# A change to a kernel

A Trainium2 kernel in raw Bass. Each change is traced through the code before it is run; then its result is given, and at the end why.

## The inputs

From the reference program:

~~~python
D_MODEL = 1024
BATCH = 1
SEQ = 512
DEPTH = 2
N_MIXERS = 2
N_ATTN_LAYERS = (DEPTH + 1) // 2
N_RWKV_LAYERS = DEPTH // 2
HEAD_DIM = 64
N_HEADS = D_MODEL // HEAD_DIM
N_META = 16
BLOCK = 128
D_FF = ((-(-8 * D_MODEL // 3)) + 255) // 256 * 256
DECAY_LORA = max(32, int(round(1.8 * D_MODEL ** 0.5 / 32)) * 32)
AAA_LORA = max(32, int(round(1.8 * D_MODEL ** 0.5 / 32)) * 32)
MV_LORA = max(32, int(round(1.3 * D_MODEL ** 0.5 / 32)) * 32)
GATE_LORA = max(32, int(round(0.6 * D_MODEL ** 0.8 / 32)) * 32)
RMS_EPS = 1e-6
GN_EPS = 64e-5
L2_EPS = 1e-12
kernel_name = 'hybrid_stickbreak_rwkv7_block'
_drawn_inputs = setup_inputs
def setup_inputs(seed: int = 0) -> dict:
    key = jax.random.key(seed)
    ks = jax.random.split(key, 32)
    D, H, N, F = D_MODEL, N_HEADS, HEAD_DIM, D_FF
    NA, NR = N_ATTN_LAYERS, N_RWKV_LAYERS
    def nrm(k, shape, scale):
        return jax.random.normal(k, shape, jnp.float32) * scale
    return {
        'x': nrm(ks[0], (BATCH, SEQ, D), 1.0),
        'meta_tokens': nrm(ks[1], (N_META, D), 1.0),
        'attn_norm': 1.0 + nrm(ks[2], (NA, D), 0.05),
        'w_qkv': nrm(ks[3], (NA, D, 3 * D), D ** -0.5),
        'w_o_attn': nrm(ks[4], (NA, D, D), D ** -0.5),
        'rwkv_norm': 1.0 + nrm(ks[5], (NR, D), 0.05),
        'rwkv_mu': jax.random.uniform(ks[6], (NR, 6, D), jnp.float32),
        'w_rkv': nrm(ks[7], (NR, 3, D, D), D ** -0.5),
        'w_o_rwkv': nrm(ks[8], (NR, D, D), D ** -0.5),
        'w0': jax.random.uniform(ks[9], (NR, D), jnp.float32, minval=-6.5, maxval=-1.5),
        'w1': nrm(ks[10], (NR, D, DECAY_LORA), D ** -0.5),
        'w2': nrm(ks[11], (NR, DECAY_LORA, D), DECAY_LORA ** -0.5),
        'a0': nrm(ks[12], (NR, D), 0.1),
        'a1': nrm(ks[13], (NR, D, AAA_LORA), D ** -0.5),
        'a2': nrm(ks[14], (NR, AAA_LORA, D), AAA_LORA ** -0.5),
        'v0': 1.0 + nrm(ks[15], (NR, D), 0.1),
        'v1': nrm(ks[16], (NR, D, MV_LORA), D ** -0.5),
        'v2': nrm(ks[17], (NR, MV_LORA, D), MV_LORA ** -0.5),
        'g1': nrm(ks[18], (NR, D, GATE_LORA), D ** -0.5),
        'g2': nrm(ks[19], (NR, GATE_LORA, D), GATE_LORA ** -0.5),
        'k_k': 0.85 + nrm(ks[20], (NR, D), 0.05),
        'k_a': 1.0 + nrm(ks[21], (NR, D), 0.05),
        'r_k': nrm(ks[22], (NR, H, N), 0.1),
        'ln_x_w': 1.0 + nrm(ks[23], (NR, D), 0.05),
        'ln_x_b': nrm(ks[24], (NR, D), 0.01),
        'ffn_norm': 1.0 + nrm(ks[25], (DEPTH, D), 0.05),
        'w_ffn_in': nrm(ks[26], (DEPTH, D, 2 * F), D ** -0.5),
        'w_ffn_out': nrm(ks[27], (DEPTH, F, D), F ** -0.5),
        'final_norm': 1.0 + nrm(ks[28], (D,), 0.05),
    }
def setup_inputs(seed=0):
    import zlib
    import numpy as np
    out = dict(_drawn_inputs(seed))
    spreads = {}
    factors = {'w1': 2.951,
     'w2': 2.902,
     'a0': 3.776,
     'v0': 72.452,
     'k_k': 2.712,
     'ln_x_w': 2.853,
     'ln_x_b': 8.0,
     'v1': 2.739,
     'v2': 2.753}
    for name, (base, spread) in spreads.items():
        noise = np.random.default_rng([zlib.crc32(name.encode()), seed]).standard_normal(out[name].shape)
        drawn = base * np.exp(spread * noise) if base else spread * noise
        out[name] = jnp.asarray(drawn.astype(out[name].dtype))
    for name, factor in factors.items():
        out[name] = (out[name] * factor).astype(out[name].dtype)
    return out
~~~

## The kernel

This version passes the check below. Parts that the changes do not touch are left out, as marked.

~~~python
import math
import concourse.bass as bass
from concourse import mybir
from concourse.alu_op_type import AluOpType as ALU
from contextlib import ExitStack
F32 = mybir.dt.float32
F32R = mybir.dt.float32r
ACT = mybir.ActivationFunctionType
ds = bass.ds
P = 128
D = 1024
T = 528
META = 16
SEQ = T - META
KT = D // P
HALF = T // 2
# ... lines 17 to 24 left out
GROUPS = SEQ // P
C = 64
# ... lines 27 to 34 left out
INPUTS = ['x', 'meta_tokens', 'attn_norm', 'w_qkv', 'w_o_attn', 'rwkv_norm', 'rwkv_mu', 'w_rkv', 'w_o_rwkv',
          'w0', 'w1', 'w2', 'a0', 'a1', 'a2', 'v0', 'v1', 'v2', 'g1', 'g2', 'k_k', 'k_a', 'r_k', 'ln_x_w', 'ln_x_b',
          'ffn_norm', 'w_ffn_in', 'w_ffn_out', 'final_norm']
VECTORS = [('attn_norm', 0), ('rwkv_norm', 0), ('mu', 0), ('mu', 1), ('mu', 2), ('mu', 3), ('mu', 4), ('mu', 5),
# ... lines 39 to 46 left out
def flat(ap):
    return ap.rearrange("p a b -> p (a b)")
def setup(nc, d, ctx):
# ... lines 50 to 56 left out
    k.res = k.sb("res", [P, KT, T])
# ... lines 58 to 64 left out
    k.ident = k.sb("ident", [P, P])
    k.ones = k.sb("ones", [P, P])
    k.vec = k.sb("vec", [P, len(VECTORS), KT])
    k.rstd = k.sb("rstd", [P, T])
    k.eps = k.sb("eps", [P, 3])
    k.psg = ctx.enter_context(nc.psum_tensor("psg", [P, 4, 512], F32))
    k.psx = ctx.enter_context(nc.psum_tensor("psx", [P, 4, 512], F32))
# ... lines 72 to 79 left out
    k.x_hi, k.x_lo = (k.sb(n, [P, KT, T], F32R) for n in ("x_hi", "x_lo"))
# ... lines 81 to 84 left out
def vcol(k, name, which=0):
    n = VECTORS.index((name, which))
    return lambda m: k.vec[:, n, ds(m, 1)]
def load_unit(k, sp, j, src, kt):
    rows, _, cols = src.shape
    sp.dma_start(k.raw[j][0:rows, 0:kt, 0:cols], src).then_inc(k.raw_loaded[j].h, 16)
# ... lines 91 to 95 left out
class Gemm:
    def __init__(self, src, kt, bodies, fresh=False):
        self.src, self.kt, self.bodies = src, kt, bodies
        self.fresh = fresh
def gemm_sync(k, sp, g, nxt):
    def load_body(i, at, stage):
        for j in range(2):
            sp.wait_ge(k.lo_ready[j].h, k.bodies + i + 1)
            load_unit(k, sp, j, stage.src(at, j), stage.kt)
# ... lines 105 to 109 left out
def halves(k, j):
    return k.psg[:, 2 * j:2 * j + 2, 0:k.half]
def begin_at(k, t0):
    k.t0, k.half = t0, (T - t0) // 2
def as_halves(ap):
    return ap.rearrange("p o (a b) -> p (o a) b", a=2)
def live(k, ap, m):
    return as_halves(ap[:, ds(m, 1), k.t0:T])
PIECES = [(0, 0, 512, 0, META), (1, 0, 400, 1, 128), (1, 400, 32, 0, 0), (2, 0, 272, 2, 256), (2, 272, 144, 3, 384),
          (2, 416, 16, 4, 512)]
BANK_AT = [0, 512, 944]
SCORES = 1376
# ... lines 122 to 127 stand in the diff
    return slice(BANK_AT[bank] + col + skip, BANK_AT[bank] + col + width)
class Attention:
    def __init__(self, k, d, nxt):
        self.k, self.d, self.nxt = k, d, nxt
# ... lines 132 to 143 stand in the diff
        k = self.k
        b = State()
        area = Area(k.nc, k.high_base, SBUF_END)
        b.o_hi, b.o_lo = (area.tile(f"o_{n}", [P, KT, T], F32R) for n in ("hi", "lo"))
        b.o_end = area.at
        b.tok = area.tile("tok", [P, 5, D])
        b.rows = area.tile("rows", [P, 2, P])
        b.sq = [area.tile(f"x_sq{q}", [P, T]) for q in range(2)]
        b.acc = area.tile("x_acc", [P, T])
# ... lines 153 to 158 left out
        b.att = b.rest
        self.b = b
        return b
    def banks(self, i):
        k = self.k
        if i == 0:
            return k.psg[:, 0, 0:HALF], k.psg[:, 1, 0:HALF]
        return k.psg[:, 3, 0:HALF], k.psx[:, 3, 0:HALF]
    def scores(self, hp, which):
# ... lines 168 to 190 stand in the diff
        sp.wait_ge(self.v_saved.h, 16 * PAIRS)
    def scalar(self, act):
        k, d, b, nc = self.k, self.d, self.b, self.k.nc
        gain = vcol(k, 'attn_norm')
        for n, (name, which) in enumerate(VECTORS):
            src = d['rwkv_mu'][0] if name == 'mu' else d[name]
            if name == 'final_norm':
                src = src.rearrange("(a f) -> a f", a=1)
            if name == 'r_k':
# ... lines 200 to 210 stand in the diff
            if m >= 2:
                act.wait_ge(self.acc_r.h, m - 1)
            nc.scalar.activation(b.sq[m % 2][:], k.res[:, m, :], ACT.Square).then_inc(self.sq_r.h, 1)
        unit_hi(k, act, 2, KT)
        act.wait_ge(self.sum_d.h, 1)
        nc.scalar.activation(k.rstd[:].rearrange("p (a b) -> p a b", a=2), k.psx[:, 0:2, 0:HALF], ACT.Ln, scale=1.0 / D,
                             bias=k.eps[:, 0:1]).then_inc(self.rs_r.h, 1)
        act.wait_ge(self.rs_r.h, 1)
        nc.scalar.activation(k.rstd[:], k.rstd[:], ACT.Exp, scale=-0.5).then_inc(self.rs_r.h, 1)
        def exponent(p, hp, which):
            n = 4 * p + 2 * hp + which
            act.wait_ge(self.clip_r.h, n + 1)
            part = self.part(b.rest[hp], which)
            nc.scalar.activation(part, part, ACT.Exp).then_inc(self.exp_r.h, 1)
        def logarithm(p, hp, which):
            n = 4 * p + 2 * hp + which
            act.wait_ge(self.exp_r.h, n + 1)
            part = self.part(b.rest[hp], which)
            nc.scalar.activation(part, part, ACT.Ln, bias=k.eps[:, 1:2]).then_inc(self.ln_r.h, 1)
        def rest_high(p, hp, which):
            n = 4 * p + 2 * hp + which
# ... lines 232 to 234 left out
            nc.scalar.activation(self.part(b.rest_hi[hp], which), self.part(b.rest[hp], which), ACT.Copy)\
                .then_inc(self.rhi_r.h, 1)
        def attend(p, hp):
            act.wait_ge(self.later_d.h, 2 * p + hp + 1)
            for which in range(2):
                nc.scalar.activation(self.part(b.att[hp], which), self.scores(hp, which), ACT.Exp).then_inc(self.att_r.h, 1)
        for p in range(PAIRS):
# ... lines 242 to 258 left out
            if not last:
                unit_hi(k, act, 3 * p + 5, KT)
            act.wait_ge(self.out_d.h, p + 1)
            nc.scalar.activation(b.o_hi[:, p, META:T], k.psg[:, 0, :], ACT.Copy)
            nc.scalar.activation(b.o_hi[:, p, 0:META], k.psg[:, 1, 0:META], ACT.Copy).then_inc(self.ohi_r.h, 1)
    def part(self, t, which):
        banks, width, cols = NEAR[which]
        return t[:, cols].rearrange("p (a b) -> p a b", b=width)
# ... lines 267 to 278 stand in the diff
                                           ALU.subtract).then_inc(self.xl_r.h, 1)
        def evict(i, c):
            cols = slice(c * HALF, c * HALF + HALF)
            ps = self.banks(i)[c]
            if c == 0:
                dve.wait_ge(self.half_d.h, i + 1)
            else:
                dve.wait_ge(k.unit_done[i % 2].h, i // 2 + 1)
            freed = self.half_r if c == 0 else k.psum_free[i % 2]
            p, which = i // 3, i % 3
            if which == 0:
                nc.vector.scalar_tensor_tensor(b.q[:, cols], ps, HD ** -0.5, k.rstd[:, cols], ALU.mult,
                                               ALU.mult).then_inc(freed.h, 1)
            elif which == 1:
# ... lines 293 to 297 left out
        def clip(p, hp, which):
            if which == 0:
                dve.wait_ge(self.z_d.h, 2 * p + hp + 1)
            if p and which == 0:
                dve.wait_ge(self.out_d.h, p)
            nc.vector.tensor_scalar(self.part(b.rest[hp], which), self.scores(hp, which), EXP_MAX, None,
                                    ALU.min).then_inc(self.clip_r.h, 1)
        def softplus(p, hp, which):
            dve.wait_ge(self.ln_r.h, 4 * p + 2 * hp + which + 1)
            part = self.part(b.rest[hp], which)
            nc.vector.tensor_tensor(part, part, self.scores(hp, which), ALU.max).then_inc(self.rest_r.h, 1)
        def rest_low(p, hp):
            n = 4 * p + 2 * hp + 1
# ... lines 311 to 327 stand in the diff
        evict(0, 1)
        evict(1, 0)
        evict(1, 1)
        for p in range(PAIRS):
            last = p == PAIRS - 1
            unit_lo(k, dve, 3 * p + 3, KT)
            clip(p, 0, 0)
            clip(p, 0, 1)
# ... lines 336 to 351 left out
            nc.vector.tensor_copy(b.vtok[:, 0:4, :], k.psx[:, 0, :].rearrange("p (g f) -> p g f", g=4))
            nc.vector.tensor_copy(b.vtok[0:META, 4, :], k.psx[0:META, 1, 0:P]).then_inc(self.vt_r.h, 1)
# ... lines 354 to 357 left out
            nc.vector.tensor_tensor(b.o_lo[:, p, 0:META], k.psg[:, 1, 0:META], b.o_hi[:, p, 0:META].bitcast(F32), ALU.subtract)
            nc.vector.tensor_tensor(b.o_lo[:, p, META:T], k.psg[:, 0, :], b.o_hi[:, p, META:T].bitcast(F32),
# ... lines 360 to 362 left out
    def gpsimd(self, pool):
# ... lines 364 to 366 left out
        nc.gpsimd.memset(k.ident[:], 0.0).then_inc(self.const_r.h, 1)
        nc.gpsimd.memset(k.ones[:], 1.0).then_inc(self.const_r.h, 1)
        nc.gpsimd.memset(k.eps[:, 0:1], RMS_EPS).then_inc(self.const_r.h, 1)
        nc.gpsimd.memset(k.eps[:, 1:2], 1.0).then_inc(self.const_r.h, 1)
        nc.gpsimd.memset(k.eps[:, 2:3], GN_EPS).then_inc(self.const_r.h, 1)
        pool.wait_ge(self.const_r.h, 5)
        nc.gpsimd.affine_select(out=k.ident[:], in_=k.ident[:], compare_op=ALU.not_equal, fill=1.0, base=0,
                                pattern=[[-1, P]], channel_multiplier=1).then_inc(self.const_r.h, 1)
        nc.gpsimd.memset(b.work[0][:], 0.0).then_inc(self.made_r.h, 1)
        nc.gpsimd.memset(b.work[1][:], -1.0).then_inc(self.made_r.h, 1)
        nc.gpsimd.memset(b.work[2][:], -1.0).then_inc(self.made_r.h, 1)
        nc.gpsimd.memset(b.vtok[:, 4, :], 0.0).then_inc(self.made_r.h, 1)
        nc.gpsimd.memset(b.kk[:, T:5 * P], 0.0).then_inc(self.made_r.h, 1)
        pool.wait_ge(self.made_r.h, 5)
        nc.gpsimd.affine_select(out=b.work[0][:], in_=b.work[0][:], compare_op=ALU.is_gt, fill=MASKED, base=0,
                                pattern=[[1, P]], channel_multiplier=-1).then_inc(self.made_r.h, 1)
        nc.gpsimd.affine_select(out=b.work[1][:], in_=b.work[1][:], compare_op=ALU.is_ge, fill=0.0, base=0,
                                pattern=[[-1, P]], channel_multiplier=1).then_inc(self.made_r.h, 1)
        pool.wait_ge(self.made_r.h, 7)
        pool.wait_ge(self.const_r.h, 6)
        nc.gpsimd.tensor_copy(b.neg[:], b.work[0][:])
        nc.gpsimd.tensor_copy(b.tri[:], b.work[1][:])
        nc.gpsimd.tensor_copy(b.minus[:], b.work[2][:])
# ... lines 390 to 396 stand in the diff
        for p in range(PAIRS):
            for hp in range(2):
                n = 4 * p + 2 * hp
                pool.wait_ge(self.rhi_r.h, n + 1)
                nc.gpsimd.tensor_tensor(self.part(b.rest_lo[hp], 0), self.part(b.rest[hp], 0),
# ... lines 402 to 416 stand in the diff
            hi, lo = k.x_hi[:, t, c * HALF:c * HALF + HALF], k.x_lo[:, t, c * HALF:c * HALF + HALF]
            for n, (w, x) in enumerate(((k.w_hi[j], hi), (k.w_hi[j], lo), (k.w_lo[j], hi))):
                done = mm(out, w[:, t, :], x, start=t == 0 and n == 0, stop=t == KT - 1 and n == 2)
            if t == KT - 1:
                done.then_inc(self.half_d.h if c == 0 else k.unit_done[j].h, 1)
        def half(i, c):
            if c == 0:
                pe.wait_ge(k.lo_ready[i % 2].h, i // 2 + 1)
# ... lines 425 to 429 left out
        def z(p):
# ... lines 431 to 435 left out
            for bank, col, width, key, t0 in PIECES:
                for hp, ps in enumerate((k.psg, k.psx)):
                    rows = slice(HD * hp, HD * hp + HD)
                    mm(ps[:, bank, col:col + width], b.kk[rows, key * P:key * P + P], b.q[rows, t0:t0 + width],
                       start=col == 0, stop=True, skip_group_check=True)
            for hp, ps in enumerate((k.psg, k.psx)):
                for bank, col, width, key, t0 in PIECES:
                    skip = t0 - key * P
                    size = min(width, P - skip)
                    done = mm(ps[:, bank, col:col + size], b.ident_r[:], b.neg[:, skip:skip + size], start=False, stop=True,
                              skip_group_check=True)
                done.then_inc(self.z_d.h, 1)
        def later(p, hp):
            ps = (k.psg, k.psx)[hp]
            pe.wait_ge(self.rlo_near.h, 2 * p + hp + 1)
            pe.wait_ge(self.rlo_far.h, 2 * p + hp + 1)
            for a, (bank, col, width, key, t0) in enumerate(PIECES):
                for r in (b.rest_hi[hp], b.rest_lo[hp]):
                    mm(ps[:, bank, col:col + width], b.tri[:], r[:, piece_cols(a)], start=False, stop=True,
                       skip_group_check=True)
            for a, (bank, col, width, key, t0) in enumerate(PIECES):
                for c, (_, _, width2, key2, t2) in enumerate(PIECES):
                    if key2 > key and a != 2:
                        at = col + t2 - t0
                        for r in (b.rest_hi[hp], b.rest_lo[hp]):
                            done = mm(ps[:, bank, at:at + width2], b.minus[:], r[:, piece_cols(c)], start=False, stop=True,
                                      skip_group_check=True)
            done.then_inc(self.later_d.h, 1)
        def turn_v(p):
            self.wait_freed(pe, 3 * p + 2)
            pe.wait_ge(self.att_r.h, 4 * p + 4)
            for g in range(5):
                size = P if g < 4 else META
                out = k.psx[:, 0, g * P:g * P + P] if g < 4 else k.psx[0:META, 1, 0:P]
                done = nc.tensor.transpose(out, b.v[:, g * P:g * P + size], k.ident[:])
            done.then_inc(self.vt_d.h, 1)
        def values(p):
            pe.wait_ge(self.vt_r.h, p + 1)
            for a, (bank, col, width, key, t0) in enumerate(PIECES):
                for hp in range(2):
                    rows = slice(HD * hp, HD * hp + HD)
                    if a != 2:
                        mm(k.psg[rows, 0, t0 - META:SEQ], b.vtok[:, key, rows], b.att[hp][:, piece_cols(a)], start=a == 0,
                           stop=a == 5, skip_group_check=True)
            for hp in range(2):
                rows = slice(HD * hp, HD * hp + HD)
                at = piece_cols(2).start
                done = mm(k.psg[rows, 1, 0:META], b.vtok[:, 0, rows], b.att[hp][:, at:at + META], start=True, stop=True,
# ... lines 484 to 496 stand in the diff
            if t < KT:
# ... lines 498 to 516 stand in the diff
            half(3 * p + 2, 0)
            half(3 * p + 2, 1)
            if fill:
                half(3 * p + 3, 0)
            later(p, 0)
            later(p, 1)
            if fill:
                half(3 * p + 3, 1)
            turn_v(p)
# ... lines 526 to 551 left out
def columns(w, rows, at):
    r0, n = rows
    view = w[r0 * P:(r0 + n) * P, :].rearrange("(t p) c -> p t c", p=P)
    return lambda i, j: view[:, :, ds(at(i, j) * P, P)]
# ... lines 556 to 559 left out
        out.append(Gemm(columns(w_in, (0, KT), lambda i, j, half=half: j * FT + half * FHALF + i), KT, FHALF,
                        fresh=fresh and half == 0))
        out.append(Gemm(columns(w_out, (half * FHALF, FHALF), lambda i, j: 2 * i + j), FHALF, KT // 2))
    return out
def unit_load(k, sp, u, src, kt):
    j = u % 2
    sp.wait_ge(k.lo_ready[j].h, u // 2)
    load_unit(k, sp, j, src, kt)
# ... lines 568 to 576 left out
def unit_products(k, pe, u, rows, spans, x_hi, x_lo, first, last):
    j = u % 2
    for c, (at, size) in enumerate(spans):
        for t in rows:
            hi, lo = x_hi[:, t, at:at + size], x_lo[:, t, at:at + size]
            for n, (w, x) in enumerate(((k.w_hi[j], hi), (k.w_hi[j], lo), (k.w_lo[j], hi))):
                done = k.nc.tensor.matmul(k.psg[:, 2 * j + c, 0:size], w[:, t, :], x,
                                          start=t == first and n == 0, stop=t == last and n == 2)
    return done
MLP_UNITS = KT + 2 * (2 * FHALF + KT)
class Mlp:
    def __init__(self, k, n, wo, stages, nxt):
        self.k, self.n, self.nxt, self.tail = k, n, nxt, n == 1
        self.u0 = 2 * k.bodies
        self.spans = [(0, HALF), (HALF, HALF)] if n == 0 else [(META, SEQ)]
        self.t0 = self.spans[0][0]
        self.size = self.spans[0][1]
        self.gain = vcol(k, 'ffn_norm', n)
        self.srcs = [(wo.src(m // 2, m % 2), KT) for m in range(KT)]
        for half in range(2):
            g_in, g_out = stages[2 * half], stages[2 * half + 1]
            self.srcs += [(g_in.src(r, j), KT) for r in range(FHALF) for j in range(2)]
            self.srcs += [(g_out.src(m // 2, m % 2), FHALF) for m in range(KT)]
        if nxt is not None:
            self.srcs += [(nxt.src(0, j), nxt.kt) for j in range(2)]
        self.units = MLP_UNITS
        if self.tail:
            self.turned, self.copied, self.diag_r, self.left_r, self.right_r = (
                k.sem("t_" + x) for x in ("turned", "copied", "diag", "left", "right"))
        else:
            self.half_d, self.half_r = k.sem("half_done"), k.sem("half_added")
        names = ("sq", "sums_in", "x_hi", "x_lo", "sum", "rs", "sig", "act", "prod", "mid_hi", "mid_lo")
        (self.sq_r, self.acc_r, self.xh_r, self.xl_r, self.sum_r, self.rs_r, self.sg_r, self.p_r,
         self.prod_r, self.mh_r, self.ml_r) = (k.sem(f"m{n}_" + x) for x in names)
    def cols(self, t):
        return t[:, self.t0:T].rearrange("p (a b) -> p a b", b=self.size)
    def psum(self, j):
        return self.k.psg[:, 2 * j:2 * j + len(self.spans), 0:self.size]
# ... lines 615 to 628 left out
    def sync(self, sp):
        for i in range(2, len(self.srcs)):
            src, kt = self.srcs[i]
            unit_load(self.k, sp, self.u0 + i, src, kt)
# ... lines 633 to 638 left out
    def scalar(self, act, b):
        k, nc = self.k, self.k.nc
        nc.scalar.preload_act_table_set("natural_log_exp_and_others")
        for m in range(KT):
            self.hi(act, m + 2)
            self.wait_freed(act, m)
            nc.scalar.activation(b.x_hi[:, m, self.t0:T], k.res[:, m, self.t0:T], ACT.Copy,
                                 scale=self.gain(m)).then_inc(self.xh_r.h, 1)
            if m >= 2:
                act.wait_ge(self.acc_r.h, m - 1)
            nc.scalar.activation(b.sq[m % 2][:, self.t0:T], k.res[:, m, self.t0:T], ACT.Square).then_inc(self.sq_r.h, 1)
        act.wait_ge(self.sum_r.h, 1)
        nc.scalar.activation(self.cols(k.rstd), k.psx[:, 0:len(self.spans), 0:self.size], ACT.Ln, scale=1.0 / D,
# ... lines 652 to 654 left out
        for half in range(2):
# ... lines 656 to 667 left out
            elif half == 1:
# ... lines 669 to 672 left out
    def vector(self, dve, b):
        k, nc = self.k, self.k.nc
        def accumulate(m):
            dve.wait_ge(self.sq_r.h, m + 1)
            if m == 1:
                nc.vector.tensor_tensor(b.acc[:, self.t0:T], b.sq[0][:, self.t0:T], b.sq[1][:, self.t0:T],
                                        ALU.add).then_inc(self.acc_r.h, 2)
            elif m > 1:
                dve.wait_ge(self.acc_r.h, m)
                nc.vector.tensor_tensor(b.acc[:, self.t0:T], b.acc[:, self.t0:T], b.sq[m % 2][:, self.t0:T],
                                        ALU.add).then_inc(self.acc_r.h, 1)
        def accumulate_tail(m):
            dve.wait_ge(self.sq_r.h, KT + m + 1)
            if m == 1:
                nc.vector.tensor_tensor(b.acc[:, self.t0:T], b.sq[0][:, self.t0:T], b.sq[1][:, self.t0:T],
                                        ALU.add).then_inc(self.acc_r.h, 2)
            elif m > 1:
                dve.wait_ge(self.acc_r.h, KT + m)
                nc.vector.tensor_tensor(b.acc[:, self.t0:T], b.acc[:, self.t0:T], b.sq[m % 2][:, self.t0:T],
                                        ALU.add).then_inc(self.acc_r.h, 1)
        def low(m):
            dve.wait_ge(self.xh_r.h, m + 1)
            nc.vector.scalar_tensor_tensor(b.x_lo[:, m, self.t0:T], k.res[:, m, self.t0:T], self.gain(m),
                                           b.x_hi[:, m, self.t0:T].bitcast(F32), ALU.mult,
                                           ALU.subtract).then_inc(self.xl_r.h, 1)
        def residual(i, m):
            self.wait_done(dve, i)
            row = self.cols(k.res[:, m, :])
            nc.vector.tensor_tensor(row, row, self.psum(i % 2), ALU.add).then_inc(self.freed(i), 1)
        def residual_halves(i, m):
            dve.wait_ge(self.half_d.h, 1)
            row = k.res[:, m, :]
            nc.vector.tensor_tensor(row[:, 0:HALF], row[:, 0:HALF], k.psg[:, 2 * (i % 2), 0:HALF], ALU.add)\
                .then_inc(self.half_r.h, 1)
            self.wait_done(dve, i)
            nc.vector.tensor_tensor(row[:, HALF:T], row[:, HALF:T], k.psg[:, 2 * (i % 2) + 1, 0:HALF], ALU.add)\
# ... lines 709 to 753 left out
        if self.tail:
            dve.wait_ge(self.rs_r.h, 4)
            for g in range(GROUPS):
                if g == 0:
                    dve.wait_ge(self.copied.h, GROUPS)
                nc.vector.tensor_scalar(b.tok[:, g, 0:D // 2], b.tok[:, g, 0:D // 2], b.rs4[:, g:g + 1], None,
                                        ALU.mult).then_inc(self.left_r.h, 1)
            nc.vector.tensor_scalar(b.tok[:, GROUPS - 1, D // 2:D], k.psx[:, GROUPS - 1, :], b.rs4[:, GROUPS - 1:GROUPS],
                                    None, ALU.mult).then_inc(self.left_r.h, 1)
    def tail_scalar(self, act, b):
        k, nc = self.k, self.k.nc
        nc.scalar.preload_act_table_set("natural_log_exp_and_others")
        for m in range(KT):
# ... lines 767 to 769 left out
            if m >= 2:
                act.wait_ge(self.acc_r.h, KT + m - 1)
            nc.scalar.activation(b.sq[m % 2][:, self.t0:T], k.res[:, m, self.t0:T], ACT.Square).then_inc(self.sq_r.h, 1)
            if m == 4:
                act.wait_ge(self.turned.h, 1)
                for g in range(GROUPS):
                    nc.scalar.activation(b.tok[:, g, 0:D // 2], k.psx[:, g, :], ACT.Copy).then_inc(self.copied.h, 1)
        act.wait_ge(self.sum_r.h, 2)
        nc.scalar.activation(b.rs4[:], k.psg[:, 1, 0:2 * GROUPS].rearrange("p (g o) -> p g o", o=2)[:, :, 0], ACT.Ln,
                             scale=1.0 / D, bias=k.eps[:, 0:1]).then_inc(self.rs_r.h, 1)
# ... lines 780 to 782 left out
        act.wait_ge(self.turned.h, 2)
        for g in range(GROUPS - 1):
            nc.scalar.activation(b.tok[:, g, D // 2:D], k.psx[:, g, :], ACT.Copy, scale=b.rs4[:, g:g + 1])\
                .then_inc(self.right_r.h, 1)
    def next_norm(self, act, b):
        k, nc = self.k, self.k.nc
        nc.scalar.preload_act_table_set("natural_log_exp_and_others")
        for m in range(KT):
            i = self.out_unit(1, m)
            self.hi(act, i + 2)
            if m >= 2:
                act.wait_ge(self.acc_r.h, KT + m - 1)
            if m < KT - 1:
                self.wait_freed(act, i)
                nc.scalar.activation(b.sq[m % 2][:], k.res[:, m, :], ACT.Square).then_inc(self.sq_r.h, 1)
        row, last = k.res[:, KT - 1, :], b.sq[(KT - 1) % 2]
        act.wait_ge(self.half_r.h, 1)
        nc.scalar.activation(last[:, 0:HALF], row[:, 0:HALF], ACT.Square).then_inc(self.sq_r.h, 1)
        self.wait_freed(act, self.out_unit(1, KT - 1))
        nc.scalar.activation(last[:, HALF:T], row[:, HALF:T], ACT.Square).then_inc(self.sq_r.h, 1)
# ... lines 803 to 807 left out
    def next_sums(self, pe, b):
        k = self.k
        pe.wait_ge(self.acc_r.h, 2 * KT - 1)
        last = b.sq[(KT - 1) % 2]
        for c, (at, size) in enumerate(self.spans):
            k.nc.tensor.matmul(k.psx[:, c, 0:size], k.ones[:], b.acc[:, at:at + size], start=True, stop=False)
        for c, (at, size) in enumerate(self.spans):
            pe.wait_ge(self.sq_r.h, 2 * KT + c)
            done = k.nc.tensor.matmul(k.psx[:, c, 0:size], k.ones[:], last[:, at:at + size], start=False, stop=True)
        done.then_inc(self.sum_r.h, 1)
    def tail_turn(self, pe, b, m):
# ... lines 819 to 822 left out
        if m == KT // 2:
            pe.wait_ge(self.copied.h, GROUPS)
# ... lines 825 to 829 left out
        if q == KT // 2 - 1:
            done.then_inc(self.turned.h, 1)
    def tail_sums(self, pe, b):
        k = self.k
        pe.wait_ge(self.acc_r.h, 2 * KT - 1)
# ... lines 835 to 838 left out
        pe.wait_ge(self.sq_r.h, 2 * KT)
# ... lines 840 to 844 left out
    def tail_sync(self, sp, b, out):
        view = out[0].rearrange("(g p) f -> g p f", p=P)
        for g in range(GROUPS):
            sp.wait_ge(self.left_r.h, g + 1)
            sp.dma_start(view[g][:, 0:D // 2], b.tok[:, g, 0:D // 2]).then_inc(self.k.stored.h, 16)
            if g < GROUPS - 1:
                sp.wait_ge(self.right_r.h, g + 1)
            else:
                sp.wait_ge(self.left_r.h, GROUPS + 1)
            sp.dma_start(view[g][:, D // 2:D], b.tok[:, g, D // 2:D]).then_inc(self.k.stored.h, 16)
        sp.wait_ge(self.k.stored.h, self.k.stored.n + 16 * 2 * GROUPS)
    def gpsimd(self, pool, b):
        nc = self.k.nc
        if self.tail:
            gain = vcol(self.k, 'final_norm')
            for m in range(KT):
                nc.gpsimd.tensor_scalar(b.diag[:, m, :], self.k.ident[:], gain(m), None, ALU.mult).then_inc(self.diag_r.h, 1)
# ... lines 862 to 867 left out
    def tensor(self, pe, b):
# ... lines 869 to 874 left out
        def products(i, rows, x_hi, x_lo, count, spans=None):
# ... lines 876 to 879 left out
        for half in range(2):
            for i in range(self.gate_unit(half, 0), self.out_unit(half, 0)):
                u = begin(i)
                if i == KT:
# ... lines 884 to 893 left out
                    pe.wait_ge(self.acc_r.h, KT)
# ... lines 895 to 898 left out
                else:
                    products(i, range(KT), b.x_hi, b.x_lo, KT).then_inc(k.unit_done[u % 2].h, 1)
# ... lines 901 to 927 left out
        k, (at, size) = self.k, self.spans[c]
# ... lines 929 to 969 left out
    b.x_hi, b.x_lo = k.x_hi, k.x_lo
    b.mid_hi, b.mid_lo = (sb(f"mid_{p}", [P, FHALF, T], F32R) for p in ("hi", "lo"))
    b.gate, b.sig, b.up, b.acc = (sb(n, [P, T]) for n in ("gate", "sig", "up", "acc"))
    b.sq = [sb(f"row_sq{q}", [P, T]) for q in range(2)]
    Mlp(k, 0, wo, stages, nxt).run(b)
def mlp_last(k, wo, stages, out, base, free):
    def at(name, shape, offset, dt=F32):
# ... lines 977 to 980 left out
    b.x_hi, b.x_lo = at("x3_hi", [P, KT, T], 0, F32R), at("x3_lo", [P, KT, T], arr, F32R)
    b.mid_hi, b.mid_lo = (at(f"mid1_{p}", [P, FHALF, T], 2 * arr + q * mid, F32R) for q, p in enumerate(("hi", "lo")))
    b.gate, b.sig, b.up, b.acc, sq0, sq1 = (at(f"{n}_1", [P, T], 2 * arr + 2 * mid + q * row)
                                            for q, n in enumerate(("gate", "sig", "up", "acc", "row_sq0", "row_sq1")))
    b.sq = [sq0, sq1]
# ... lines 986 to 988 left out
    b.tok = late.tile("tok_out", [P, GROUPS, D])
# ... lines 990 to 1005 left out
    for n, (first, second, rank) in LORA.items():
# ... lines 1007 to 1012 left out
    for n, which in (('r', 0), ('k', 1), ('v_big', 2)):
# ... lines 1014 to 1020 left out
class Area:
    def __init__(self, nc, at, end):
        self.nc, self.at, self.end = nc, at, end
    def tile(self, name, shape, dt=F32):
        size = 4
        for n in shape[1:]:
            size *= n
        at = -(-self.at // 32) * 32
        assert at + size <= self.end, name
        self.at = at + size
# ... lines 1031 to 1038 left out
class Front:
# ... lines 1040 to 1045 left out
        for first, second, name in ((V1, V2, 'v'), (W1, W2, 'w'), (A1, A2, 'a')):
# ... lines 1047 to 1059 left out
    def src(self, i, j):
# ... lines 1061 to 1083 left out
    def part(self, act, n):
        m = n % KT
        if n < KT:
            if n == 0:
                act.wait_ge(self.const_r.h, 1)
# ... lines 1089 to 1110 left out
    def sync(self, sp):
        k, r = self.k, self.r
        sp.wait_ge(self.rs_r.h, 1)
        sp.dma_start(k.res_kept, k.res[:]).then_inc(self.spilled.h, 16)
# ... lines 1115 to 1123 left out
    def scalar(self, act):
        k, r, nc = self.k, self.r, self.k.nc
        def second(which, out, bias):
            for m in range(KT):
                if m < KT - 1:
                    act.wait_ge(self.turn_d.h, (KT - 1) * which + m + 1)
                else:
                    self.wait_done(act, (V2, W2, A2)[which])
# ... lines 1132 to 1148 left out
        def square(m):
# ... lines 1150 to 1152 left out
            nc.scalar.activation(r.sq[m % 2][:].rearrange("p (a b) -> p a b", a=2), real(r.kk_in, m), ACT.Square,
                                 scale=vcol(k, 'k_k')(m)).then_inc(self.sq_r.h, 1)
# ... lines 1155 to 1409 left out
    def gpsimd(self, pool):
        k, r, nc = self.k, self.r, self.k.nc
        n = VECTORS.index(('k_a', 0))
        at = VECTORS.index(('mu', 0))
        nc.gpsimd.tensor_scalar(r.omu[:], k.vec[:, at:at + 6, :], -1.0, 1.0, ALU.mult, ALU.add).then_inc(self.const_r.h, 1)
# ... lines 1415 to 1447 left out
    def tensor(self, pe):
# ... lines 1449 to 1455 left out
        def row_products(i, n, c):
            j, t = (self.u0 + i) % 2, n % KT
            hi, lo = self.dest(n)
            at, size = spans[c]
# ... lines 1460 to 1469 left out
        def unit_by_rows(i, first):
            begin(i)
            for t in range(KT):
                self.wait_low(pe, first + t)
                for c in range(2):
                    row_products(i, first + t, c)
        def second(i, rank, which):
# ... lines 1477 to 1480 left out
            for m in range(KT):
# ... lines 1482 to 1489 left out
                done.then_inc(self.turn_d.h if m < KT - 1 else k.unit_done[j].h, 1)
        def head_sums(*ms):
            for m in ms:
                pe.wait_ge(self.sq_r.h, m + 1)
# ... lines 1494 to 1564 left out
def chunk_masks(k, ch, pool):
# ... lines 1566 to 1572 left out
    for hp in range(2):
        rows = slice(C * hp, C * hp + C)
# ... lines 1575 to 1579 left out
        for e, mask in enumerate(ch.cross):
            w = 2 ** (e + 1)
            view = mask[rows, :].rearrange("p (g w) -> p g w", w=w)
            steps.append((view, ALU.is_ge, 0.0, 0, [[-2 * w, C // (2 * w)], [0, w]], 1))
            steps.append((view, ALU.is_ge, 0.0, w - 1, [[2 * w, C // (2 * w)], [0, w]], -1))
        for view, op, fill, base, pattern, by in steps:
# ... lines 1586 to 1595 left out
def chunk_stage(k, r):
    nc = k.nc
    with ExitStack() as tmp:
# ... lines 1599 to 1613 left out
        turned = [k.raw[n // 2][:, (n % 2) * half_unit:(n % 2 + 1) * half_unit, :].rearrange("p a (b c) -> p (a b) c", c=C)
# ... lines 1615 to 1652 left out
        with nc.Block() as block:
            @block.sync
            def _(sp):
                sp.dma_start(k.res[:], k.res_kept).then_inc(res_in.h, 16)
# ... lines 1657 to 1728 left out
            def _(dve):
# ... lines 1730 to 1781 left out
                def masks(mask):
# ... lines 1783 to 1790 left out
                def reads(n, p, half):
                    nc.vector.tensor_tensor(arm[p][:].rearrange("p (b m) c -> p b m c", b=2)[:, :, pairs(half), :],
                                            quad_ps[:, :, :, C:2 * C], masks(ch.incl[:]), ALU.mult).then_inc(arm_r.h, 1)
# ... lines 1794 to 1834 left out
                dve.wait_ge(zero_r.h, len(turned) + 1)
                steps(dve, step)
            @block.tensor
            def _(pe):
                mm = nc.tensor.matmul
# ... lines 1840 to 1873 left out
                def quads(n, p, half, parts=(0, 1)):
# ... lines 1875 to 1878 left out
                    first = half * KT + parts[0] * KT // 2
# ... lines 1880 to 2017 left out
def rwkv_arrays(k):
# ... lines 2019 to 2035 left out
    r.sq = [area.tile(f"kk_sq{q}", [P, T]) for q in range(2)]
# ... lines 2037 to 2041 left out
    rows = k.res[:].rearrange("p a b -> p (a b)")
# ... lines 2043 to 2048 left out
def output_stage(k, g, nxt, r, g_hid):
# ... lines 2050 to 2052 left out
    prod, cent, sq, rs = ([r.gs[:, 2 * n + q, 0:SEQ] for q in range(2)] for n in range(4))
# ... lines 2054 to 2058 left out
    prod_r, cent_r, sq_r, var_r, rs_r, bon_r, y_r, fin_r, sums, hid_in, hid_h, hid_l, gate_d = (
        k.sem("o_" + n) for n in ("prod", "cent", "sq", "var", "rs", "bonus", "y", "fin", "sums", "hid_in", "hid_hi",
                                  "hid_lo", "gate_done"))
    area = Area(nc, r.free, SBUF_END)
    with nc.Block() as block:
# ... lines 2064 to 2072 left out
        def _(act):
# ... lines 2074 to 2079 left out
            def high(m):
                act.wait_ge(fin_r.h, m + 1)
                nc.scalar.activation(k.x_hi[:, m, META:T], fin[m % 2], ACT.Copy).then_inc(k.xh_ready.h, 1)
            for m in range(KT):
                q = m % 2
                act.wait_ge(cent_r.h, m + 1)
                nc.scalar.activation(sq[q], cent[q], ACT.Square).then_inc(sq_r.h, 1)
# ... lines 2087 to 2101 left out
        def _(dve):
# ... lines 2103 to 2122 left out
            for m in range(KT):
# ... lines 2124 to 2126 left out
                dve.wait_ge(sums.h, m + 1)
# ... lines 2128 to 2145 left out
        def _(pe):
# ... lines 2147 to 2149 left out
            def head_sums(m):
# ... lines 2151 to 2155 left out
                nc.tensor.matmul(ps[q][:, BONUS, :], r.heads[:], prod[q], start=True, stop=True).then_inc(sums.h, 1)
            head_sums(0)
            for m in range(KT):
# ... lines 2159 to 2168 left out
                pe.wait_ge(sq_r.h, m + 1)
                nc.tensor.matmul(ps[q][:, VAR, :], r.heads[:], sq[q], start=True, stop=True).then_inc(var_r.h, 1)
# ... lines 2171 to 2193 left out
~~~

## The check

Each version is built for the chip and then run in the instruction-level simulator with its race detector on. The run must end, and the outputs must be finite and agree with the reference within bounds. A version can fail by a data race, a semaphore race, a deadlock, NaN or inf, wrong values, a read of memory that it has not written, or a refusal by the build. The simulator fills memory that was never written with NaN and refuses most reads of bytes that still belong to an earlier tile. The race detector takes semaphore waits and drains, with what follows from them, as order. Queue order serves between TensorE's matmuls and transposes, except in the row-tile case below; on another engine it does not order a compute instruction's write after an earlier compute instruction's read, whatever the distance. It also counts as data races, when nothing orders them, two engines on one PSUM bank and 32-partition quadrant, reads included; two matmuls from different row tiles of one tiling mode into one bank and quadrant; and two Pool instructions in which different Q7 cores both read or both write the same 16 partitions, the cores being counted from each operand's start partition. A wait on an engine's compute instruction covers its earlier compute instructions. Most reads of SBUF or PSUM bytes last written under another tensor's name are refused, padding included.

## Change 1, to the kernel above

~~~diff
--- before.py
+++ after.py
@@ -122,6 +122,7 @@
 NEAR = [(slice(0, 1), 512, slice(0, 512)), (slice(1, 3), 432, slice(512, SCORES))]
 EXP_MAX = 40.0
 PAIRS = H // 2
+ROWS_AHEAD = 3
 ATT_UNITS = 3 * PAIRS
 def piece_cols(n, skip=0):
     bank, col, width, _, _ = PIECES[n]
@@ -132,12 +133,14 @@
         view = d['w_qkv'][0].rearrange("(t p) c -> p t c", p=P)
         self.srcs = [view[:, :, (KT * which + p) * P:(KT * which + p + 1) * P] for p in range(PAIRS) for which in range(3)]
         self.srcs += [nxt.src(0, j) for j in range(2)]
-        (self.const_r, self.made_r, self.x_in, self.vec_in, self.vec_d, self.vec_r, self.turn_d, self.res_r, self.xh_r,
+        (self.const_r, self.made_r, self.first_in, self.x_in, self.x_late, self.vec_in, self.first_d,
+         self.first_r, self.vec_d, self.vec_r, self.turn_d, self.res_r, self.xh_r,
          self.xl_r, self.sq_r, self.acc_r, self.sum_d, self.rs_r, self.half_d, self.half_r, self.z_d, self.clip_r,
          self.exp_r, self.ln_r, self.rest_r, self.rhi_r, self.rlo_near, self.rlo_far, self.later_d, self.att_r, self.vt_d,
          self.vt_r, self.out_d, self.ohi_r, self.olo_r, self.v_saved) = (
             k.sem("a_" + n) for n in (
-                "const", "masks", "x_in", "vec_in", "vec_turned", "vec", "turned", "res", "x_hi", "x_lo", "sq", "sums",
+                "const", "masks", "first_in", "x_in", "x_late", "vec_in", "first_turned", "first", "vec_turned",
+                "vec", "turned", "res", "x_hi", "x_lo", "sq", "sums",
                 "sum", "rstd", "half", "half_read", "z", "clipped", "exp", "ln", "rest", "rest_hi", "lo_near", "lo_far",
                 "later", "att", "v_turned", "v_tok", "out", "o_hi", "o_lo", "v_saved"))
     def memory(self):
@@ -168,23 +171,22 @@
         banks, width, _ = NEAR[which]
         return (self.k.psg, self.k.psx)[hp][:, banks, 0:width]
     def turned(self, m):
-        k = self.k
-        if m % 2 == 0:
-            return k.psx[:, 0, :], k.psx[:, 1, :]
-        return k.psx[:, 2, :], k.psg[:, 2, :]
+        return self.k.psx[:, m % ROWS_AHEAD, :]
     def wait_freed(self, eng, i):
         eng.wait_ge(self.k.psum_free[i % 2].h, i // 2 + 2)
     def sync(self, sp):
         k, d, b = self.k, self.d, self.b
-        sp.dma_start(b.tok[0:META, 0, :], d['meta_tokens']).then_inc(self.x_in.h, 16)
+        sp.dma_start(b.tok[0:META, 0, :], d['meta_tokens']).then_inc(self.first_in.h, 16)
         view = d['x'][0].rearrange("(g p) f -> p g f", p=P)
-        sp.dma_start(b.tok[:, 1:5, :], view).then_inc(self.x_in.h, 16)
+        sp.dma_start(b.tok[:, 1:5, 0:D // 2], view[:, :, 0:D // 2]).then_inc(self.x_in.h, 16)
         for i in range(ATT_UNITS + 2):
             if i >= 6 and i % 3 == 0:
                 p = i // 3 - 2
                 self.wait_freed(sp, 3 * p + 2)
                 sp.dma_start(k.v_first[:, p, :], b.v[:]).then_inc(self.v_saved.h, 16)
             unit_load(k, sp, i, self.srcs[i], KT)
+            if i == 0:
+                sp.dma_start(b.tok[:, 1:5, D // 2:D], view[:, :, D // 2:D]).then_inc(self.x_late.h, 16)
         p = PAIRS - 1
         self.wait_freed(sp, 3 * p + 2)
         sp.dma_start(k.v_first[:, p, :], b.v[:]).then_inc(self.v_saved.h, 16)
@@ -200,11 +202,12 @@
                 src = src.rearrange("a h n -> a (h n)")
             r = n * KT
             act.dma_start(b.rows[r % P:r % P + KT, r // P, :],
-                          src[which:which + 1, :].rearrange("a (m p) -> (a m) p", p=P)).then_inc(self.vec_in.h, 16)
+                          src[which:which + 1, :].rearrange("a (m p) -> (a m) p", p=P))\
+                .then_inc(self.vec_in.h if n else self.first_in.h, 16)
         nc.scalar.preload_act_table_set("natural_log_exp_and_others")
         unit_hi(k, act, 0, KT)
         unit_hi(k, act, 1, KT)
-        act.wait_ge(self.vec_r.h, 1)
+        act.wait_ge(self.first_r.h, 1)
         for m in range(KT):
             act.wait_ge(self.res_r.h, m + 1)
             nc.scalar.activation(k.x_hi[:, m, :], k.res[:, m, :], ACT.Copy, scale=gain(m)).then_inc(self.xh_r.h, 1)
@@ -267,12 +270,9 @@
     def vector(self, dve):
         k, b, nc = self.k, self.b, self.k.nc
         gain = vcol(k, 'attn_norm')
-        cut = META + 3 * P
         def copied(m):
             dve.wait_ge(self.turn_d.h, m + 1)
-            left, right = self.turned(m)
-            nc.vector.tensor_copy(k.res[:, m, 0:cut], left[:, 0:cut])
-            nc.vector.tensor_copy(k.res[:, m, cut:T], right[:, 0:P]).then_inc(self.res_r.h, 1)
+            nc.vector.tensor_copy(k.res[:, m, META:T], self.turned(m)).then_inc(self.res_r.h, 1)
         def low(m):
             dve.wait_ge(self.xh_r.h, m + 1)
             nc.vector.scalar_tensor_tensor(k.x_lo[:, m, :], k.res[:, m, :], gain(m), k.x_hi[:, m, :].bitcast(F32), ALU.mult,
@@ -311,17 +311,21 @@
             dve.wait_ge(self.rhi_r.h, n + 1)
             nc.vector.tensor_tensor(self.part(b.rest_lo[hp], 1), self.part(b.rest[hp], 1),
                                     self.part(b.rest_hi[hp], 1).bitcast(F32), ALU.subtract).then_inc(self.rlo_far.h, 1)
-        dve.wait_ge(self.vec_d.h, 1)
-        nc.vector.tensor_copy(flat(k.vec[:]), k.psg[:, 3, 0:len(VECTORS) * KT]).then_inc(self.vec_r.h, 1)
-        copied(0)
-        copied(1)
+        dve.wait_ge(self.first_d.h, 1)
+        nc.vector.tensor_copy(k.vec[:, 0, :], k.psg[:, 3, 0:KT])
+        nc.vector.tensor_copy(k.res[:, :, 0:META], k.psg[:, 2, 0:P].rearrange("p (m t) -> p m t", t=META))\
+            .then_inc(self.first_r.h, 1)
+        for m in range(ROWS_AHEAD):
+            copied(m)
         unit_lo(k, dve, 0, KT)
         for m in range(KT):
             low(m)
-            if m + 2 < KT:
-                copied(m + 2)
+            if m + ROWS_AHEAD < KT:
+                copied(m + ROWS_AHEAD)
             if m == 0:
                 unit_lo(k, dve, 1, KT)
+        dve.wait_ge(self.vec_d.h, 1)
+        nc.vector.tensor_copy(flat(k.vec[:])[:, KT:], k.psg[:, 2, P + KT:P + len(VECTORS) * KT]).then_inc(self.vec_r.h, 1)
         unit_lo(k, dve, 2, KT)
         dve.wait_ge(self.rs_r.h, 2)
         evict(0, 0)
@@ -390,7 +394,7 @@
         nc.gpsimd.tensor_copy(b.ident_r[:], k.ident[:]).then_inc(self.made_r.h, 1)
         pool.wait_ge(self.sq_r.h, 2)
         nc.gpsimd.tensor_tensor(b.acc[:], b.sq[0][:], b.sq[1][:], ALU.add).then_inc(self.acc_r.h, 2)
-        for m in range(2, KT):
+        for m in range(2, KT - 1):
             pool.wait_ge(self.sq_r.h, m + 1)
             pool.wait_ge(self.acc_r.h, m)
             nc.gpsimd.tensor_tensor(b.acc[:], b.acc[:], b.sq[m % 2][:], ALU.add).then_inc(self.acc_r.h, 1)
@@ -402,15 +406,16 @@
                                         self.part(b.rest_hi[hp], 0).bitcast(F32), ALU.subtract).then_inc(self.rlo_near.h, 1)
     def tensor(self, pe):
         k, b, nc = self.k, self.b, self.k.nc
-        groups = [(0, META, 0)] + [(META + P * g, P, g + 1) for g in range(4)]
         mm = nc.tensor.matmul
         def turn(m):
-            if m >= 2:
-                pe.wait_ge(self.res_r.h, m - 1)
-            left, right = self.turned(m)
-            for at, size, g in groups:
-                out = right[:, 0:P] if g == 4 else left[:, at:at + size]
-                done = nc.tensor.transpose(out, b.tok[0:size, g, m * P:m * P + P], k.ident[0:size, 0:size])
+            if m == 0:
+                pe.wait_ge(self.x_in.h, 16)
+            elif m == KT // 2:
+                pe.wait_ge(self.x_late.h, 16)
+            if m >= ROWS_AHEAD:
+                pe.wait_ge(self.res_r.h, m - ROWS_AHEAD + 1)
+            for g in range(GROUPS):
+                done = nc.tensor.transpose(self.turned(m)[:, g * P:g * P + P], b.tok[:, g + 1, m * P:m * P + P], k.ident[:])
             done.then_inc(self.turn_d.h, 1)
         def products(i, t, c):
             j, out = i % 2, self.banks(i)[c]
@@ -484,13 +489,13 @@
                           skip_group_check=True)
             done.then_inc(self.out_d.h, 1)
         pe.wait_ge(self.const_r.h, 6)
-        pe.wait_ge(self.vec_in.h, 16 * len(VECTORS))
-        left = len(VECTORS) * KT - P
-        nc.tensor.transpose(k.psg[:, 3, 0:P], b.rows[:, 0, :], k.ident[:])
-        nc.tensor.transpose(k.psg[:, 3, P:P + left], b.rows[0:left, 1, :], k.ident[0:left, 0:left]).then_inc(self.vec_d.h, 1)
-        pe.wait_ge(self.x_in.h, 16 * 2)
-        turn(0)
-        turn(1)
+        pe.wait_ge(self.first_in.h, 2 * 16)
+        for m in range(KT):
+            nc.tensor.transpose(k.psg[:, 2, m * META:m * META + META], b.tok[0:META, 0, m * P:m * P + P],
+                                k.ident[0:META, 0:META])
+        nc.tensor.transpose(k.psg[:, 3, 0:KT], b.rows[0:KT, 0, :], k.ident[0:KT, 0:KT]).then_inc(self.first_d.h, 1)
+        for m in range(ROWS_AHEAD):
+            turn(m)
         lag = 2
         pe.wait_ge(k.lo_ready[0].h, 1)
         for t in range(KT + lag):
@@ -498,19 +503,29 @@
                 pe.wait_ge(self.xl_r.h, t + 1)
                 products(0, t, 0)
                 products(0, t, 1)
-                if t + 2 < KT:
-                    turn(t + 2)
+                if t + ROWS_AHEAD < KT:
+                    turn(t + ROWS_AHEAD)
             if t == lag:
                 pe.wait_ge(k.lo_ready[1].h, 1)
-                pe.wait_ge(self.vec_r.h, 1)
+                pe.wait_ge(self.first_r.h, 1)
             if t >= lag:
                 products(1, t - lag, 0)
                 products(1, t - lag, 1)
             if t == KT:
-                pe.wait_ge(self.acc_r.h, KT)
+                pe.wait_ge(self.acc_r.h, KT - 1)
                 for c in range(2):
-                    done = mm(k.psx[:, c, 0:HALF], k.ones[:], b.acc[:, c * HALF:c * HALF + HALF], start=True, stop=True)
+                    mm(k.psx[:, c, 0:HALF], k.ones[:], b.acc[:, c * HALF:c * HALF + HALF], start=True, stop=False)
+                pe.wait_ge(self.sq_r.h, KT)
+                for c in range(2):
+                    done = mm(k.psx[:, c, 0:HALF], k.ones[:], b.sq[(KT - 1) % 2][:, c * HALF:c * HALF + HALF], start=False,
+                              stop=True)
                 done.then_inc(self.sum_d.h, 1)
+        pe.wait_ge(self.vec_in.h, 16 * (len(VECTORS) - 1))
+        pe.wait_ge(self.first_r.h, 1)
+        left = len(VECTORS) * KT - P
+        nc.tensor.transpose(k.psg[:, 2, P:2 * P], b.rows[:, 0, :], k.ident[:])
+        nc.tensor.transpose(k.psg[:, 2, 2 * P:2 * P + left], b.rows[0:left, 1, :], k.ident[0:left, 0:left])\
+            .then_inc(self.vec_d.h, 1)
         for p in range(PAIRS):
             fill = p < PAIRS - 1
             z(p)
~~~

### Trace

1. The hunks in order.
 - `ROWS_AHEAD = 3` is added.
 - The semaphore list gains `first_in`, `x_late`, `first_d` and `first_r`.
 - `turned(m)` becomes one bank, `psx[:, m % 3, :]`.
 - `sync` puts meta on `first_in`, x columns 0:512 on `x_in`, and columns 512:1024 on `x_late` after unit 0's load.
 - `scalar` sends vector 0's load to `first_in`. The wait on `vec_r` becomes a wait on `first_r`.
 - `vector`: `copied` writes only `res[:, m, META:T]`. The meta columns and `vec[:, 0, :]` are copied first; the rest of `vec` is copied after the row loop.
 - `gpsimd`: the accumulate loop ends at m=6.
 - `tensor`: new turns, early meta and vector-0 transposes, a sum in two accumulating steps, and late vector transposes into psg bank 2.

2. Names against strings. Targets run const, made, first_in, x_in, x_late, vec_in, first_d, first_r, vec_d, vec_r, turn_d, res_r, xh_r. Strings run const, masks, first_in, x_in, x_late, vec_in, first_turned, first, vec_turned, vec, turned, res, x_hi. They line up. `k.sem` is in left-out lines; four more semaphores are a small addition.

3. Input loads. `first_in` gets +16 from meta (SP) and +16 from row block n=0 (ACT), and the PE waits for `2 * 16`, the whole sum, so no partial count can pass. `x_in` now has one DMA and a wait of 16; `x_late` likewise. `vec_in` has `len(VECTORS) - 1` DMAs and a wait of 16 times that. Turns m=0..3 read tok columns up to 512, covered by `x_in`; m=4..7 read 512:1024, covered by the `x_late` wait at `m == KT // 2`. The late DMA sits behind unit 0's load, which waits `lo_ready[0] >= 0`, so SP reaches it at once.

4. First transposes. Eight outputs of 16 columns fill psg bank 2, columns 0:128, from `b.tok[0:META, 0, ...]`. `b.rows[0:KT, 0, :]` gives [128, 8] in psg bank 3, and index 0 of `VECTORS` is `attn_norm`. The DVE view `(m t)` with t=16 matches `res[:, :, 0:META]` of shape [128, 8, 16]. `first_d` is on the last transpose; matmuls complete in program order, so it covers the nine. All operands start at partition 0, hence one row tile.

5. Does ACT read `vec` or the meta columns too early? `act.wait_ge(self.first_r.h, 1)` stands before its m loop, and `first_r` is on the second DVE copy, whose wait covers the earlier one. DVE's own `low(m)` reads both through `xh_r`, which follows that ACT wait. Only `attn_norm`, column block 0, is used there. Block 0 and the later `[:, KT:]` write are disjoint.

6. Turn ring. Banks for m=0..7 are psx 0,1,2,0,1,2,0,1. `turn(3)` waits `res_r >= 1`, copied(0); `turn(5)` waits 3, copied(2); `turn(7)` waits 5, copied(4), which read bank 1. Each wait names the last reader of the bank. Four transposes of 128 columns fill exactly 512, and `res[:, m, 16:528]` is 512 wide.

7. Could the pipeline deadlock? PE issues turns 0..2, then waits `lo_ready[0] >= 1`. DVE does copied 0..2, then `unit_lo(0)`. At t=0 PE needs `xl_r >= 1`, from low(0), which needs xh_r from ACT after `first_r`; copied(3) comes after low(0) and needs turn(3), issued after the t=0 products. Middle, t=3: low(3) needs res_r 4, copied(3), already past; turn(6) follows. Last, t=4 issues turn(7) and DVE's copied(7) follows low(4). The trips close.

8. Does the later `vec_d` wait on DVE block the PE? PE reaches the late transposes after t=9, needing `acc_r` 7, `sq_r` 8, `lo_ready[1]` and xl_r 8. DVE supplies unit_lo(0), unit_lo(1) and all lows before its `vec_d` wait. `unit_lo(2)` feeds only later units. No cycle.

9. Accumulator counts. m=1 adds 2; m=2..6 add five, total 7, matching `KT - 1`. ACT at m=7 waits 6, meaning the m=5 add that read sq[1] is finished. Square 7 then stays in sq[1], and PE reads `b.sq[(KT - 1) % 2]` after `sq_r >= 8`. The first two matmuls have start=True in separate banks, the second pair start=False over the same 264 columns, so by the Trainium skill's PSUM page they add where the bit was set.

10. May those sum matmuls hit psx bank 1 while DVE still reads turn 7? `acc_r` 7 shows only square 6. However, at t=7 PE waited `xl_r >= 8`; low(7) follows xh_r 8, which follows `res_r` 8, set by copied(7). That chain orders it.

11. Bank 3 of psg: `products(1, 0, 0)` at t=2 starts after `first_r`, so DVE's read of columns 0:8 is over. psx bank 3 has no other early user. Banks 0 and 1 hold unit 0 alone.

12. Bank 2 of psg: the late transposes write 128:256 and 256 onward after `first_r`. VECTORS is partly left out; `left` comes from the same formula as before, and `P + len * KT` equals `2P + left`, so the copied range is exactly written. It begins at `P + KT`, vector 1's first column. The next writer is `z(0)`. Its waits are left out, but it reads `b.q` and `b.kk`, produced by DVE evicts that come after the vec copy in program order; a wait on them covers that copy.

13. Lifetime of `b.rows` and `b.sq[1]`, now read later. Lines 153 to 158 may overlay them. Overlay writers would be the DVE evicts and what depends on them: evict(0,0) follows both `vec_d` and `rs_r >= 2`, and `rs_r` follows `sum_d`, on the final sum matmul. Pool's early memsets would already meet the initial loads if they overlapped, and the change moves neither.

14. Removed `vec_r` waits: ACT's and PE's are both replaced by `first_r`. Other vectors are read in later stages; within the printed attention code only `gain` is used.

15. Weighing. No fault follows from the printed lines. The riskiest new access is the sum into psx bank 1 behind a lowered `acc_r` count; `pe.wait_ge(self.xl_r.h, t + 1)` at t=7 closes it. Residual doubt lies in the hidden `z` waits and the overlay. The forecast is a pass.

Verdict before the run: it passes the check (chance of passing: 88 in 100).

### Result

The version passed the check. It also gave the right result on a Trainium2 chip.

## Why change 1 passed

A near version failed with a semaphore race:

~~~text
SemaphoreRace: PE (I-1071) waits for semaphore $117 a_x_in >= 16, which can be met by SP (I-77) (incremented it to 16) and also by SP (I-80) (incremented it to 32): on hardware the wait may pass after either.
~~~

From that version to this one (the hunks that bear on the fault; 5 others are left out):

~~~diff
--- before.py
+++ after.py
@@ -134,11 +134,11 @@
         self.srcs = [view[:, :, (KT * which + p) * P:(KT * which + p + 1) * P] for p in range(PAIRS) for which in range(3)]
         self.srcs += [nxt.src(0, j) for j in range(2)]
-        (self.const_r, self.made_r, self.meta_in, self.x_in, self.gain_in, self.vec_in, self.gain_d, self.gain_r, self.meta_d,
-         self.meta_r, self.vec_d, self.vec_r, self.turn_d, self.res_r, self.xh_r,
+        (self.const_r, self.made_r, self.first_in, self.x_in, self.x_late, self.vec_in, self.first_d,
+         self.first_r, self.vec_d, self.vec_r, self.turn_d, self.res_r, self.xh_r,
          self.xl_r, self.sq_r, self.acc_r, self.sum_d, self.rs_r, self.half_d, self.half_r, self.z_d, self.clip_r,
          self.exp_r, self.ln_r, self.rest_r, self.rhi_r, self.rlo_near, self.rlo_far, self.later_d, self.att_r, self.vt_d,
          self.vt_r, self.out_d, self.ohi_r, self.olo_r, self.v_saved) = (
             k.sem("a_" + n) for n in (
-                "const", "masks", "meta_in", "x_in", "gain_in", "vec_in", "gain_turned", "gain", "meta_turned", "meta", "vec_turned",
+                "const", "masks", "first_in", "x_in", "x_late", "vec_in", "first_turned", "first", "vec_turned",
                 "vec", "turned", "res", "x_hi", "x_lo", "sq", "sums",
                 "sum", "rstd", "half", "half_read", "z", "clipped", "exp", "ln", "rest", "rest_hi", "lo_near", "lo_far",
@@ -177,5 +177,5 @@
     def sync(self, sp):
         k, d, b = self.k, self.d, self.b
-        sp.dma_start(b.tok[0:META, 0, :], d['meta_tokens']).then_inc(self.meta_in.h, 16)
+        sp.dma_start(b.tok[0:META, 0, :], d['meta_tokens']).then_inc(self.first_in.h, 16)
         view = d['x'][0].rearrange("(g p) f -> p g f", p=P)
         sp.dma_start(b.tok[:, 1:5, 0:D // 2], view[:, :, 0:D // 2]).then_inc(self.x_in.h, 16)
@@ -187,5 +187,5 @@
             unit_load(k, sp, i, self.srcs[i], KT)
             if i == 0:
-                sp.dma_start(b.tok[:, 1:5, D // 2:D], view[:, :, D // 2:D]).then_inc(self.x_in.h, 16)
+                sp.dma_start(b.tok[:, 1:5, D // 2:D], view[:, :, D // 2:D]).then_inc(self.x_late.h, 16)
         p = PAIRS - 1
         self.wait_freed(sp, 3 * p + 2)
@@ -414,5 +412,5 @@
                 pe.wait_ge(self.x_in.h, 16)
             elif m == KT // 2:
-                pe.wait_ge(self.x_in.h, 2 * 16)
+                pe.wait_ge(self.x_late.h, 16)
             if m >= ROWS_AHEAD:
                 pe.wait_ge(self.res_r.h, m - ROWS_AHEAD + 1)
~~~

The place that could most easily have broken is the split load of x. `turn(0)` may start on columns 0:512 alone, while `turn(4)` needs columns 512:1024, so the PE waits at two points for two DMAs.

In the near version both DMAs raised `x_in`. The message names that pair: `a_x_in >= 16` "can be met by SP (I-77) (incremented it to 16) and also by SP (I-80) (incremented it to 32)". I-80 is likely the late half, which carried `.then_inc(self.x_in.h, 16)` after unit 0's load.

The rule comes from the message and from the Trainium skill's DMA page: a DMA's 16 is made of separate engine completions, so with two DMAs in flight on one semaphore a partial wait can pass before the first has landed.

Here `self.x_late.h` gives the second half its own semaphore, and `pe.wait_ge(self.x_late.h, 16)` stands at `m == KT // 2`. `first_in` is now shared by two DMAs, but its only printed wait is `2 * 16`, the full sum, which no partial arrival can meet. The merge of the meta and gain semaphores into `first_in`, `first_d` and `first_r` is not what the message complains of.

The trace in hindsight. Step 3 decided it: one DMA on `x_in` with a wait of 16, likewise `x_late`, and the whole sum awaited on `first_in`. The recount holds: 16 + 16 = 32 there, and `len(VECTORS) - 1` DMAs on `vec_in`.

Step 9's counts also hold: 2 + 5 = 7 = `KT - 1`. So do step 6's ring waits 1, 3 and 5.

Step 15 ranked the sum into psx bank 1 as riskiest, whereas the near run broke at the x load, which step 3 had closed.

Step 12 rested on the left-out waits of `z`, and step 13 on the left-out memory lines 153 to 158. The pass settles both doubts for the simulator; the chip run also gave the right result.

To carry over. When one load is split into DMAs that are awaited at different points, check that each part has its own semaphore, or that the later part's increments are ordered after the wait for the earlier part or after the earlier part's increments. A semaphore shared by DMAs in flight is sound where the wait is for the sum of all of them.
